# A change to a kernel

A Trainium2 kernel in Tile. Each change is traced through the code before it is run; then its result is given, and at the end why.

## The inputs

From the reference program:

~~~python
D_MODEL = 1024
BATCH = 1
SEQ = 256
DEPTH = 2
N_META = 16
CHUNK = 128
PAD = CHUNK
ROPE_THETA = 10000.0
EPS = 1e-6
LB_FLOOR = 1e-30
RET_HEADS = 4
RET_DK = 128
RET_DV = 256
HG_HEADS = 8
HG_DK = 128
HG_DV = 128
DA_HEADS = 8
DA_DH = 64
DA_DV = 2 * DA_DH
N_BRANCH = 3
BRANCH_WIDTH = 1024
D_FF = 2816
CONV_W = 3
Q_BLOCK = 128
MASK_VALUE = -1e30
RET_QK_W = RET_HEADS * RET_DK
RET_V_W = RET_HEADS * RET_DV
HG_K_W = HG_HEADS * HG_DK
HG_V_W = HG_HEADS * HG_DV
DA_QK_W = DA_HEADS * 2 * DA_DH
DA_V_W = DA_HEADS * DA_DV
IN_SPLITS = (RET_QK_W, RET_QK_W, RET_V_W, RET_V_W, HG_K_W, HG_K_W, HG_V_W, HG_V_W, DA_QK_W, DA_QK_W, DA_V_W, N_BRANCH * D_MODEL)
IN_WIDTH = sum(IN_SPLITS)
F32 = jnp.float32
MLA_HEADS = 4
MLA_Q_RANK = 256
MLA_KV_RANK = 128
MLA_NOPE = 64
MLA_ROPE = 32
MLA_V = 64
CONV_WIDTH = 256
CONV_K = 3
DSA_HEADS = 4
DSA_HEAD_DIM = 64
IDX_HEADS = 8
IDX_DIM = 32
DSA_TOPK_MAX = 256
GLA_HEADS = 4
GLA_DK = 32
GLA_DV = 64
GLA_GATE_RANK = 16
GLA_TAU = 16.0
def setup_inputs(seed=0):
    out = dict(first_inputs(seed))
    for name, value in second_inputs(seed + 1).items():
        if name != "x":
            out[name + "_2"] = value
    return out
def setup_inputs(seed=0):
    import zlib
    import numpy as np
    out = dict(_drawn_inputs(seed))
    spreads = {}
    factors = {'mla_q_norm_g_2': 6.956, 'mla_kv_norm_g_2': 3.991, 'gla_b_gate_2': 2.868}
    for name, (base, spread) in spreads.items():
        noise = np.random.default_rng([zlib.crc32(name.encode()), seed]).standard_normal(out[name].shape)
        drawn = base * np.exp(spread * noise) if base else spread * noise
        out[name] = __import__('jax').numpy.asarray(drawn.astype(out[name].dtype))
    for name, factor in factors.items():
        out[name] = (out[name] * factor).astype(out[name].dtype)
    return out
~~~

## The kernel

This version passes the check below. Parts that the changes do not touch are left out, as marked.

~~~python
import math
from collections import deque
from contextlib import ExitStack
import numpy as np
import concourse.bass as bass
import concourse.tile as tile
from concourse import mybir
from concourse._compat import with_exitstack
F32 = mybir.dt.float32
F32R = mybir.dt.float32r
BF16 = mybir.dt.bfloat16
U8 = mybir.dt.uint8
# ... lines 13 to 16 left out
P = 128
D = 1024
KD = D // P
SEQ = 256
NM = 16
NT = NM + SEQ
DEPTH = 2
DFF = 2816
KF = DFF // P
EPS = 1e-6
NEG = -1e30
LB_FLOOR = 1e-30
THETA = 10000.0
BR1 = (1, 2, 0)
BR2 = (1, 0, 3, 2)
# ... lines 32 to 40 stand in the diff
for _n, _w in (("cq", 256), ("ckv", 128), ("krope", 32), ("cb", 256), ("cc", 256), ("cx", 256),
               ("dq", 256), ("dk", 64), ("dv", 64), ("iq", 256), ("ik", 32), ("iw", 8),
               ("gq", 128), ("gk", 128), ("gv", 256), ("glr", 16), ("gr", 256), ("gate", 4096)):
    IN2[_n] = _o
    _o += _w
LEVELS = (64, 32, 16, 8, 4, 2, 1)
def shape_constants():
    f = np.float32
    t = np.arange(NT, dtype=f)
# ... lines 50 to 55 left out
    same = (q[:, None] // NM) == (q[None, :] // NM)
# ... lines 57 to 67 left out
    cols = np.stack([inv2, sg2, even, 1.0 - even], axis=1)
    c1 = np.concatenate([ident, caus, metam, cda, sda, cre, sre, cols], axis=1).astype(f)
# ... lines 70 to 77 left out
    qq = np.arange(SEQ)
    gap = qq[None, :] - k[:, None]
    d0 = np.where(gap[:, None, :] >= 0, np.exp(lg[None, :, None] * np.maximum(gap, 0)[:, None, :]), 0.0) * sc
    dm = np.zeros((P, 2, SEQ))
# ... lines 82 to 89 left out
VECS = (("nmix", "norm_mix_g"), ("nffn", "norm_ffn_g"), ("nfin", "norm_final_g"), ("lb", "hg_lb"),
        ("sub", "da_subln_g"), ("amix", "attn_norm_g_2"), ("affn", "ffn_norm_g_2"), ("afin", "final_norm_g_2"),
# ... lines 92 to 94 left out
for _n, _w in (("nmix", 16), ("nffn", 16), ("nfin", 8), ("lb", 16), ("sub", 2), ("amix", 16), ("affn", 16),
# ... lines 96 to 101 left out
def weight_plan():
    units, chunks = {}, []
    def unit(key, kind, w, nk, cols):
        nf = sum(c[1] for c in cols)
        step = max(1, CHUNK // nf)
        for k0 in range(0, nk, step):
            n = min(step, nk - k0)
            chunks.append((n, nf, [(c[2] if len(c) > 2 else w, k0, n, c[0], c[1]) for c in cols]))
        units.setdefault(key, []).append((kind, nk, nf, -(-nk // step)))
    def feats(key, w, nk, c0, nf, first_k=False):
        c = c0
        while c < c0 + nf:
            wd = 512 if first_k and c == c0 and nf >= 512 else 256
            unit(key, "k" if wd == 512 else "f", w, nk, [(c, wd)])
            c += wd
    for li in range(DEPTH):
        w = ("w_in", li)
        o = dict(rq=0, rk=512, rv=1024, rg=2048, hq=3072, hf=4096, hi=5120, hg=6144, dq=7168, dk=8192, dv=9216, mg=10240)
        for g in range(2):
            for i, nm in enumerate(("hf", "hq", "hi", "hg")):
                feats((li, nm, g), w, KD, o[nm] + 512 * g, 512, first_k=(g == 0 and i == 0))
        for g in range(2):
            for nm in ("dk", "dq", "dv"):
                feats((li, nm, g), w, KD, o[nm] + 512 * g, 512)
        for nm in ("rk", "rq"):
            feats((li, nm, 0), w, KD, o[nm], 512)
        for g in range(2):
            for nm in ("rv", "rg"):
                feats((li, nm, g), w, KD, o[nm] + 512 * g, 512)
        for i, br in enumerate(BR1):
            for b in BR1[i + (i > 0):i + 2]:
                feats((li, "mg", b), w, KD, o["mg"] + 1024 * b, 1024)
            feats((li, "wb", br), ("w_branch", li, br), KD, 0, 1024)
        for i in range(2):
            unit((li, "wo", i), "k", ("w_out", li), KD, [(512 * i, 512)])
        for j in range(KF // 2):
            wf = ("w_ffn_in", li)
            if j == 0:
                unit((li, "fi", j), "k", wf, KD, [(0, 256), (DFF, 256)])
            else:
# ... lines 142 to 145 left out
    for li in range(DEPTH):
        w = ("w_in_2", li)
        o = IN2
        unit((li, "2a"), "k", w, KD, [(o["iq"], 256), (o["cq"], 256)])
        unit((li, "2misc"), "f", w, KD, [(o["krope"], 32), (o["krope"] + 16, 16), (o["krope"], 16), (o["ik"], 40), (o["glr"], 24)])
        unit((li, "2b"), "f", w, KD, [(o["ckv"], 128), (o["dk"], 128)])
# ... lines 152 to 162 left out
        for i, br in enumerate(BR2):
            for b in BR2[i + (i > 0):i + 2]:
                feats((li, "2gate", b), w, KD, o["gate"] + 1024 * b, 1024)
            for c in (0, 512):
                unit((li, "2wb", br), "f", ("w_branch_2", li, br), 2, [(c, 512)])
# ... lines 168 to 179 left out
def lay_out(x):
# ... lines 181 to 183 left out
    for i, (nk, nf, srcs) in enumerate(chunks):
# ... lines 185 to 194 left out
    xt = xt.reshape(KD, P, NT).transpose(1, 0, 2).reshape(P, -1)
    out = {"ws": ws, "xv": np.concatenate(vec + [xt], axis=1), "cvw": conv.reshape(DEPTH, -1, P).transpose(2, 0, 1)}
    return {n: np.ascontiguousarray(v) for n, v in out.items()}
class Stream:
    def __init__(self, tc, src, chunks, raw_pool, hl_pool, raw_bufs, ahead):
        self.tc, self.nc = tc, tc.nc
        self.src, self.chunks = src, chunks
        self.raw_pool, self.hl_pool = raw_pool, hl_pool
        self.raw_bufs, self.ahead = raw_bufs, ahead
        self.raws, self.parts = {}, {}
        self.small = 4
        self.n_dma = self.n_split = self.n_get = 0
    def _dma(self):
# ... lines 208 to 210 left out
        raw = self.raw_pool.tile([P, BLOCK], F32, name="wraw", tag="wraw")
        for j, (nk, nf, _) in enumerate(self.chunks[i:i + 2]):
# ... lines 213 to 220 left out
    def _split(self):
# ... lines 222 to 227 left out
        raw = self.raws.pop(i)
        h = self.hl_pool.tile([P, nk, nf], F32R, name="wh", tag="wh")
        l = self.hl_pool.tile([P, nk, nf], F32R, name="wl", tag="wl")
        self.nc.scalar.activation(h, raw, AF.Copy)
        self.nc.vector.tensor_tensor(l, raw, h.bitcast(F32), ALU.subtract)
# ... lines 233 to 236 left out
    def get(self):
# ... lines 238 to 241 left out
        return self.parts.pop(i)
class Background:
    def __init__(self):
        self.lanes = [deque(), deque(), deque()]
        self.turn = 0
        self.credit = 0.0
    def add(self, g, lane=0, key=None):
# ... lines 249 to 268 left out
    def need(self, *keys):
        def left():
            return [l for l, q in enumerate(self.lanes) if any(k in keys for k, _ in q)]
# ... lines 272 to 275 left out
def kernel_body(ctx: ExitStack, tc: tile.TileContext, a: dict):
    nc = tc.nc
    V, S, T, G = nc.vector, nc.scalar, nc.tensor, nc.gpsimd
    PSUM = bass.MemoryType.PSUM
    const = ctx.enter_context(tc.tile_pool(name="const", bufs=1))
    rawp = ctx.enter_context(tc.tile_pool(name="rawp", bufs=RAWB))
# ... lines 282 to 290 stand in the diff
        return pools["act"].tile(list(shape), dt, name=name, tag="sm", bufs=24)
    def one(name, shape, dt=F32):
        return pools["act"].tile(list(shape), dt, name=name, tag=name, bufs=1)
    def psm(name, shape):
        return ps_mx.tile(list(shape), F32, name=name, tag="mx")
    tt, ts, stt = V.tensor_tensor, V.tensor_scalar, V.scalar_tensor_tensor
    b1 = ExitStack()
    pools["act"] = b1.enter_context(tc.tile_pool(name="act1", bufs=1))
    xv = const.tile([P, NVEC + KD * NT], F32, name="xv")
    vec, XR = xv[:, 0:NVEC], xv[:, NVEC:].rearrange("p (k t) -> p k t", t=NT)
    c1 = const.tile([P, 3 * P + 4 * NT + 4], F32, name="c1")
    cvw = const.tile([P, DEPTH, 4 * 2 * KF], F32, name="cvw")
    ident = c1[:, 0:P]
    o0 = 3 * P
    cda, sda = c1[:, o0:o0 + NT], c1[:, o0 + NT:o0 + 2 * NT]
    cre, sre = c1[:, o0 + 2 * NT:o0 + 3 * NT], c1[:, o0 + 3 * NT:o0 + 4 * NT]
    ccol = c1[:, o0 + 4 * NT:]
    lmask = const.tile([P, len(LEVELS), P], U8, name="lmask")
    ident_b = const.tile([P, P], BF16, name="ident_b")
    caus_b = const.tile([P, P], BF16, name="caus_b")
    metam_b = const.tile([P, P], BF16, name="metam_b")
# ... lines 312 to 319 stand in the diff
    units, chunks = weight_plan()
    st = Stream(tc, a["ws"], chunks, rawp, hlp, RAWB, AHEAD)
    bg = Background()
    def lin(key, xs, n, evac, nbg=1, each=None, mx=False):
        idx = 0
        for kind, nk, nf, nch in units[key]:
            nft = nf // P
            if kind == "k":
                pss = [ps_lin.tile([P, 512], F32, name="lin", tag="lin") for _ in range(nft)]
                k = 0
                for _ in range(nch):
                    h, l = st.get()
                    for kk in range(h.shape[1]):
                        xh, xl = xs(k)
                        for f in range(nft):
                            hf, lf = h[:, kk, f * P:(f + 1) * P], l[:, kk, f * P:(f + 1) * P]
                            T.matmul(pss[f][:, :n], hf, xh, start=(k == 0), stop=False)
                            T.matmul(pss[f][:, :n], lf, xh, start=False, stop=False)
                            T.matmul(pss[f][:, :n], hf, xl, start=False, stop=(k == nk - 1))
# ... lines 339 to 346 left out
            else:
                chs = [st.get() for _ in range(nch)]
                for f in range(nft):
                    ps = psm("linm", (P, 512)) if mx else ps_lin.tile([P, 512], F32, name="lin", tag="lin")
                    k = 0
                    for h, l in chs:
                        for kk in range(h.shape[1]):
                            xh, xl = xs(k)
                            hf, lf = h[:, kk, f * P:(f + 1) * P], l[:, kk, f * P:(f + 1) * P]
                            T.matmul(ps[:, :n], hf, xh, start=(k == 0), stop=False)
                            T.matmul(ps[:, :n], lf, xh, start=False, stop=False)
                            T.matmul(ps[:, :n], hf, xl, start=False, stop=(k == nk - 1))
# ... lines 359 to 370 left out
    def sigmoid(pairs):
        act_batch([(o, i, AF.Sigmoid) for o, i in pairs])
    def silu(o, i, last):
        if last:
# ... lines 375 to 387 stand in the diff
    def split(h, l, x):
# ... lines 389 to 436 stand in the diff
        nc.sync.dma_start(xv[:, c:e], a["xv"][:, c:e])
        c = e
        if j < 4:
            st._dma()
# ... lines 441 to 444 left out
    lmf = t4("lmf", shape=(P, len(LEVELS), P))
# ... lines 446 to 448 left out
    for i, t in enumerate((ident_b, caus_b, metam_b)):
        V.tensor_copy(t, c1[:, i * P:(i + 1) * P])
    def rope_tile(out, ps, cR, sR, half, scale, q0=0):
        sw = t1("ropesw", shape=(P, NT - q0))
        out, cR, sR = out[:, q0:], cR[:, q0:], sR[:, q0:]
        for b in range(0, P, 2 * half):
            S.activation(sw[b:b + half], ps[b + half:b + 2 * half], AF.Copy, scale=scale)
            S.activation(sw[b + half:b + 2 * half], ps[b:b + half], AF.Copy, scale=scale)
        stt(out, ps, scale, cR, ALU.mult, ALU.mult)
        tt(sw, sw, sR, ALU.mult)
        tt(out, out, sw, ALU.add)
    def v_natural(vT, name):
        res = t4(name, shape=(P, 2, 4, P))
# ... lines 462 to 467 left out
    def mixer1(li, xp):
        q0 = NM - 2 if li + 1 == DEPTH else 0
        R = xp.R
        xp.normalize()
        S.preload_act_table_set(LNEXP)
        if li:
            h0, h1 = vcol("lb", 0, 8), vcol("lb", 8, 8)
# ... lines 475 to 477 left out
            for i, h in enumerate((h0, h1)):
                tt(lbt[:, i], h, m, ALU.subtract)
# ... lines 480 to 484 left out
            ts(lbt[:, 1], lbt[:, 1], LB_FLOOR, None, ALU.max)
        BH = {b: [None, None] for b in range(3)}
        BL = {b: [None, None] for b in range(3)}
        def new_branch(b, g):
            if BH[b][g] is None:
                BH[b][g] = t4(f"bh{b}{g}", F32R)
                BL[b][g] = t4(f"bl{b}{g}", F32R)
# ... lines 492 to 495 left out
        def hgrn(g, f, k, q, vT, gt):
            hs = range(4)
            m0 = 64 * g
            qf = t4("hqf")
            tt(qf, q, f, ALU.mult)
            at0 = t4("hat0", shape=(P, 4, SEQ))
            at1 = t1("hat1", shape=(P, 4, P))
            eb, ebt, o = {1: f}, t4("heb"), 0
            for s in (2, 4, 8, 16, 32, 64, 128):
                nb = (NT if s <= NM else SEQ) // s
                eb[s] = ebt.rearrange("p h t -> p (h t)")[:, o:o + 4 * nb].rearrange("p (h b) -> p h b", h=4)
                o += 4 * nb
# ... lines 508 to 519 left out
            def update(s):
# ... lines 521 to 523 left out
                nb = (NT - o) // (2 * s)
                for x, a0, c in ((k, 0, 1), (qf, s, 0)):
                    xv = x[:, :, o:].rearrange("p h (b c) -> p h b c", c=2 * s)[:, :, :, a0:a0 + s]
                    tt(xv, xv, ev[:, :, :, c:c + 1].to_broadcast([P, 4, nb, s]), ALU.mult)
# ... lines 528 to 579 left out
            for h in hs:
                r0 = m0 + 32 * (h // 2)
# ... lines 582 to 584 left out
            for hp in range(2):
                po = psm("hpo", (P, 2, 2, P))
                r0 = m0 + 32 * hp
# ... lines 588 to 598 left out
        def head_norm(po):
            p, n, w = po.shape
            sq, ms, u, r = t1("fsq", shape=(p, w)), sm("fms", (p, n)), sm("fu", (p, n)), sm("fr", (p, n))
# ... lines 602 to 612 left out
        def finish(dh, dl, x, sg=None, gcol=None):
            if gcol is None:
                o = t1("fg", shape=tuple(x.shape))
                tt(o, x, sg, ALU.mult)
                split(dh, dl, o)
            else:
                S.activation(dh, x, AF.Identity, scale=gcol)
                stt(dl, x, gcol, dh.bitcast(F32), ALU.mult, ALU.subtract)
# ... lines 621 to 692 left out
        def da(g, q, k, vT):
# ... lines 694 to 702 left out
            n0, n1 = NM + P, NT
            W = {}
            def soft(h):
# ... lines 706 to 711 left out
                sums = sm("dsum", (P, 2, 2))
                for m in range(2):
                    r0 = 64 * m
                    ps = psm("dps", (P, n0 + n1))
                    T.matmul(ps[:, 0:n0], q[r0:r0 + 64, h, NM:NM + P], k[r0:r0 + 64, h, 0:n0], start=True, stop=False)
                    T.matmul(ps[:, NM:n0], ident_b, caus_b, start=False, stop=True)
                    T.matmul(ps[:, n0:], q[r0:r0 + 64, h, NM + P:], k[r0:r0 + 64, h, :], start=True, stop=False)
                    T.matmul(ps[:, n0 + n0:], ident_b, caus_b, start=False, stop=True)
                    for i, sl in enumerate((slice(0, n0), slice(n0, n0 + n1))):
                        V.tensor_reduce(nmx[:, m, i:i + 1], ps[:, sl], AX.X, ALU.max, negate=True)
                        S.activation(p[:, m, sl], ps[:, sl], AF.Exp, bias=nmx[:, m, i:i + 1], accum_out=sums[:, m, i:i + 1])
                V.reciprocal(sums, sums)
                ts(sums[:, 1], sums[:, 1], nlam[:, 0:1], None, ALU.mult)
                for i, sl in enumerate((slice(0, n0), slice(n0, n0 + n1))):
                    ts(w[:, j, sl], p[:, 0, sl], sums[:, 0, i:i + 1], None, ALU.mult)
                    stt(w[:, j, sl], p[:, 1, sl], sums[:, 1, i:i + 1], w[:, j, sl], ALU.mult, ALU.add)
            def flip(hp):
                w = W.pop(hp)
                r0 = 64 * g + 32 * hp
                pm = psm("dpm", (P, SEQ))
                wm = t1("dwm", shape=(P, 2, 2, NM))
                for i in range(2):
                    V.tensor_copy(wm[:, i], w[:, :, i * n0:i * n0 + NM])
                    T.matmul(pm[r0:r0 + 32, i * P:(i + 1) * P], wm[:, i].rearrange("p j t -> p (j t)"), ident,
                             start=True, stop=True)
                wtm = t1("dwtm", shape=(P, 2, SEQ))
                for j in range(2):
                    ts(wtm[r0:r0 + 32, j], pm[r0:r0 + 32], ccol[r0:r0 + 32, 2 + j:3 + j], None, ALU.mult)
# ... lines 740 to 749 left out
            def values(hp, wtm, wts):
                r0 = 64 * g + 32 * hp
                po = psm("dpo", (P, 2, 2, P))
                for j in range(2):
                    h, wt = 2 * hp + j, wts[j]
                    for i in range(2):
# ... lines 756 to 758 left out
                        T.matmul(po[:, i, j], wtm[r0:r0 + 32, j, i * P:(i + 1) * P], dvst[r0:r0 + 32], start=False, stop=True)
# ... lines 760 to 779 left out
        def da_meta():
            p = t1("dmp", shape=(P, 2, P))
            nmx, sums = sm("nmx", (P, 2)), sm("dsum", (P, 2))
            for m in range(2):
                r0 = 64 * m
                ps = psm("dps", (P, P))
                T.matmul(ps, dm["q"][r0:r0 + 64].rearrange("p h t -> p (h t)"),
                         dm["k"][r0:r0 + 64].rearrange("p h t -> p (h t)"), start=True, stop=False)
                T.matmul(ps, ident_b, metam_b, start=False, stop=True)
                V.tensor_reduce(nmx[:, m:m + 1], ps, AX.X, ALU.max, negate=True)
                S.activation(p[:, m], ps, AF.Exp, bias=nmx[:, m:m + 1], accum_out=sums[:, m:m + 1])
            V.reciprocal(sums, sums)
            ts(sums[:, 1:2], sums[:, 1:2], nlam[:, 0:1], None, ALU.mult)
            w = t1("dmw", shape=(P, P))
            ts(w, p[:, 0], sums[:, 0:1], None, ALU.mult)
            stt(w, p[:, 1], sums[:, 1:2], w, ALU.mult, ALU.add)
# ... lines 796 to 803 left out
        for g in range(2):
            q, k, vT = (t4(f"d{n}") for n in ("q", "k", "v"))
            lin((li, "dk", g), xp.xs, NT, lambda i, ps: rope_tile(k[:, i], ps, cda, sda, 32, 1.0), 2)
            if q0:
                G.memset(q[:, :, 0:q0], 0.0)
            lin((li, "dq", g), from_t(xp.xs, q0), NT - q0, lambda i, ps: rope_tile(q[:, i], ps, cda, sda, 32, 0.125, q0), 2)
# ... lines 810 to 816 stand in the diff
        lin((li, "rq", 0), from_t(xp.xs, q0), NT - q0, lambda i, ps: rope_tile(rq[:, i], ps, cre, sre, 64, 1.0, q0), 2)
        rvst = one("rvst", [64, 2, P], F32)
        rsg = one("rsg", [P, 2, 4, NM], F32)
        def ret(g, vT, gt, rcd, rcm):
            vn = v_natural(vT, "rvn")
# ... lines 822 to 830 left out
            for j in range(2):
                V.tensor_copy(kmp[:, j, NM * j:NM * j + NM], rk[:, 2 * g + j, 0:NM])
            pm = psm("rpm", (P, 2, SEQ))
            r0 = 32 * g
            for j in range(2):
                T.matmul(pm[r0:r0 + 32, j], kmp[:, j], rq[:, 2 * g + j, NM:], start=True, stop=True)
            atm = t1("ratm", shape=(P, 2, SEQ))
            tt(atm[r0:r0 + 32], pm[r0:r0 + 32], rcm[r0:r0 + 32, 0:2 * SEQ].rearrange("p (a b) -> p a b", b=SEQ), ALU.mult)
            yield
            for j in range(2):
                h = 2 * g + j
                ps = psm("rps", (P, 3 * P))
                T.matmul(ps[:, 0:SEQ], rk[:, h, NM:NM + P], rq[:, h, NM:], start=True, stop=True)
                T.matmul(ps[:, SEQ:], rk[:, h, NM + P:], rq[:, h, NM + P:], start=True, stop=True)
                at = t1("rat", shape=(P, 3 * P))
                tt(at[:, 0:SEQ], ps[:, 0:SEQ], rcd[:, h], ALU.mult)
                tt(at[:, SEQ:], ps[:, SEQ:], rcd[:, h, 0:P], ALU.mult)
                yield
                po = psm("rpo", (P, 2, 2 * P))
                for i in range(2):
                    T.matmul(po[:, i], at[:, i * P:(i + 1) * P], vn[:, 0, 2 * j:2 * j + 2], start=True, stop=False)
                    if i:
                        T.matmul(po[:, i], at[:, SEQ:], vn[:, 1, 2 * j:2 * j + 2], start=False, stop=False)
                    T.matmul(po[:, i], atm[r0:r0 + 32, j, i * P:(i + 1) * P], rvst[r0:r0 + 32], start=False, stop=True)
# ... lines 855 to 858 left out
        def ret_meta(rcm):
            ps = psm("rps", (P, 64))
            km, qm = t1("rkm", shape=(P, 4, NM)), t1("rqm", shape=(P, 4, NM))
            V.tensor_copy(km, rk[:, :, 0:NM])
            V.tensor_copy(qm, rq[:, :, 0:NM])
            T.matmul(ps[0:64], km.rearrange("p h t -> p (h t)"), qm, start=True, stop=True)
            at = t1("rat", shape=(64, 64))
            tt(at, ps[0:64], rcm[0:64, 2 * SEQ:2 * SEQ + 64], ALU.mult)
# ... lines 867 to 871 left out
            pt = psm("fpt", (P, 2, 4, NM))
            for f in range(2):
                T.transpose(pt[:, f].rearrange("p h t -> p (h t)"), o[:, 0, f * P:(f + 1) * P], ident[0:64, 0:64])
            for g in range(2):
                for f in range(2):
# ... lines 877 to 883 stand in the diff
            vT, gt = t4("rv"), t4("rg")
            run_rows((li, "rv", g), vT, 2)
            run_rows((li, "rg", g), gt, 2, t0=q0)
            act_batch([(gt, gt, AF.Silu)])
            for j in range(2):
                for hf in range(2):
                    V.tensor_copy(rsg[:, hf, 2 * g + j], gt[:, 2 * j + hf, 0:NM])
            bg.add(ret(g, vT, gt, rcd, rcm), 1, ("r", g))
        bg.add(ret_meta(rcm), 1, "rm")
        y = [None, None]
        yH, yL = [None, None], [None, None]
        gates = {}
        def gate(b):
            sig = gates[b] = [t4("mg0"), t4("mg1")]
            def ev_g(i, ps):
                S.activation(sig[i // 4][:, i % 4, q0:], ps, AF.Copy)
                if i == KD - 1:
                    sigmoid([(t[:, :, q0:], t[:, :, q0:]) for t in sig])
            lin((li, "mg", b), from_t(xp.xs, q0), NT - q0, ev_g, 3)
        for bi, b in enumerate(BR1):
            for nb in BR1[bi + (bi > 0):bi + 2]:
                gate(nb)
            sig = gates.pop(b)
            if bi == 0:
                y = [t4("y0"), t4("y1")]
            bg.need(*{1: ("hm",), 2: ("dm",), 0: ("rm",)}[b])
            if bi == 2:
                yH = [t4(f"yh{i}", F32R) for i in range(2)]
                yL = [t4(f"yl{i}", F32R) for i in range(2)]
            def ev_b(i, ps):
                sg, yt = sig[i // 4][:, i % 4, q0:], y[i // 4][:, i % 4, q0:]
                if bi == 0:
                    tt(yt, ps, sg, ALU.mult)
                else:
                    tt(sg, ps, sg, ALU.mult)
                    tt(yt, yt, sg, ALU.add)
# ... lines 920 to 926 stand in the diff
                x = XR[:, j, q0:]
                tt(x, x, ps, ALU.add)
                xp2.tile(j, x)
            lin((li, "wo", i), lambda k: (yH[k // 4][:, k % 4, q0:], yL[k // 4][:, k % 4, q0:]), NT - q0, ev_o)
        return xp2
    def ffn1(li, xp, nxt, last):
        R, n = xp.R, xp.n
        xp.normalize()
        hH = [t4(f"fh{i}", F32R) for i in range(6)]
        hL = [t4(f"fl{i}", F32R) for i in range(6)]
        def conv(ps, ft, first):
            u = ps
            c = t1("cc", shape=(P, n))
            if first:
                u = t1("cu", shape=(P, n))
                tt(u, ps, R, ALU.mult)
            w = cvw[:, li]
            S.activation(c, u, AF.Identity, scale=w[:, 88 + ft:89 + ft], bias=w[:, 132 + ft:133 + ft])
            stt(c[:, 1:], u[:, :n - 1], w[:, 44 + ft:45 + ft], c[:, 1:], ALU.mult, ALU.add)
            stt(c[:, 2:], u[:, :n - 2], w[:, ft:ft + 1], c[:, 2:], ALU.mult, ALU.add)
# ... lines 947 to 961 left out
        t0 = n - SEQ if last else 0
        for i in range(2):
            def ev_o(f, ps):
                j = 4 * i + f
                x = XR[:, j, NM if last else 0:]
# ... lines 967 to 1001 stand in the diff
        pi = t1("pos_i", I32, (P, SEQ))
        psrc = a["positions_2"]
        nc.sync.dma_start(pi, bass.AP(tensor=psrc.tensor, offset=psrc.offset, ap=[[0, P], [1, SEQ]]))
        ang, n, r = (t1(f"pos_{x}", shape=(P, SEQ)) for x in "anr")
        V.tensor_copy(ang, pi)
        ts(ang, ang, ccol[:, 0:1], None, ALU.mult)
        big = 1.5 * 2.0 ** 23
        ts(n, ang, 1.0 / (2 * math.pi), big, ALU.mult, ALU.add)
        ts(n, n, -big, None, ALU.add)
# ... lines 1011 to 1013 left out
        stt(r, n, -c_1, ang, ALU.mult, ALU.add)
        stt(r, n, -c_2, r, ALU.mult, ALU.add)
        stt(r, n, -c_3, r, ALU.mult, ALU.add)
        lim = 3.1415925
        ts(r, r, lim, -lim, ALU.min, ALU.max)
        S.activation(n, r, AF.Sin)
        ts(sin2, n, ccol[:, 1:2], None, ALU.mult)
        stt(r, r, -1.0, r, ALU.mult, ALU.max)
        V.memset(hpi, math.pi / 2)
        S.activation(cos2, r, AF.Sin, scale=-1.0, bias=hpi)
    hpi = const.tile([P, 1], F32, name="hpi")
# ... lines 1025 to 1035 left out
    for li in range(DEPTH):
        nc.sync.dma_start(gup[104:120, li], a["gla_w_gate_up_2"][li])
    N2 = SEQ
# ... lines 1039 to 1042 left out
    def mixer2(li, xp):
        R = xp.R
# ... lines 1045 to 1048 left out
        def rows(dst, scale=1.0):
            def ev(i, ps):
                S.activation(dst[:, i], ps, AF.Copy, scale=scale)
            return ev
        def attention(b, scores, m0, m1, vn):
            for hp in range(2):
                po = psm("apo", (P, N2))
                for j in range(2):
                    h = 2 * hp + j
                    ps = psm("aps", (P, 3 * P))
                    for sl, qs, ks, mk, msl in ((slice(0, P), slice(0, P), slice(0, P), m0, slice(0, P)),
                                                (slice(P, 3 * P), slice(P, N2), slice(0, N2), m1,
                                                 slice(3 * P - m1.shape[-1], 3 * P))):
                        for x, (qt, kt) in enumerate(scores(h)):
                            T.matmul(ps[:, sl], qt[:, qs], kt[:, ks], start=(x == 0), stop=False)
                        T.matmul(ps[:, msl], ident_b, mk, start=False, stop=True)
                    p = t1("ap", shape=(P, 3 * P))
                    nmx, sums = sm("anmx", (P, 2)), sm("asum", (P, 2))
                    for i, sl in enumerate((slice(0, P), slice(P, 3 * P))):
                        V.tensor_reduce(nmx[:, i:i + 1], ps[:, sl], AX.X, ALU.max, negate=True)
                        S.activation(p[:, sl], ps[:, sl], AF.Exp, bias=nmx[:, i:i + 1], accum_out=sums[:, i:i + 1])
                    V.reciprocal(sums, sums)
                    for i, sl in enumerate((slice(0, P), slice(P, 3 * P))):
                        ts(p[:, sl], p[:, sl], sums[:, i:i + 1], None, ALU.mult)
# ... lines 1073 to 1084 left out
        iq, cq = w2("iq"), w2("cq")
        ikr, krr, glw = (t1(n, shape=(P, N2)) for n in ("ikr", "krr", "glw"))
        tab = t1("rtab", shape=(P, 2, N2))
        tt(tab[0:64, 0], cos2[0:64], R[0:64], ALU.mult)
        tt(tab[0:64, 1], sin2[0:64], R[0:64], ALU.mult)
        def ev_a(i, ps):
            tt((iq if i < 2 else cq)[:, i % 2], ps, R, ALU.mult)
        lin((li, "2a"), xp.raw, N2, ev_a)
        xp.norm(1)
        def ev_misc(i, ps):
# ... lines 1095 to 1099 left out
            for q in range(4):
                tt(ikr[32 * q:32 * q + 32], ps[64:96], R[64:96], ALU.mult)
            tt(glw[96:128], ps[96:128], R[96:128], ALU.mult)
# ... lines 1103 to 1106 left out
        def indexer():
# ... lines 1108 to 1111 left out
            ts(iw, pi[:, :, 0:8], 1.0 / 16, None, ALU.mult)
            s0, s1 = t1("is0", shape=(P, P)), t1("is1", shape=(P, N2))
            yield
            for h in range(8):
                r0 = 32 * (h % 4)
                ps = psm("ips", (P, 3 * P))
                qt, kt = iq[r0:r0 + 32, h // 4], ikr[r0:r0 + 32]
# ... lines 1119 to 1122 left out
                for i, (dst, sl) in enumerate(((s0, slice(0, P)), (s1, slice(P, 3 * P)))):
                    if h == 0:
                        ts(dst, rl[:, sl], iw[:, i, h:h + 1], None, ALU.mult)
                    else:
                        stt(dst, rl[:, sl], iw[:, i, h:h + 1], dst, ALU.mult, ALU.add)
# ... lines 1128 to 1130 left out
            for x, dst, n in ((s0, sel0, P), (s1, sel1, N2)):
# ... lines 1132 to 1139 left out
                ts(x, x, low, NEG, ALU.not_equal, ALU.mult)
# ... lines 1141 to 1143 left out
        ckv = t1("ckv", shape=(P, N2))
# ... lines 1145 to 1147 left out
        def ev_b(i, ps):
            if i == 0:
                tt(ckv, ps, R, ALU.mult)
            else:
                for q in range(2):
                    tt(dkr[64 * q:64 * q + 64], ps[0:64], R[0:64], ALU.mult)
                tt(dvT[64:128], ps[64:128], R[64:128], ALU.mult)
        lin((li, "2b"), xp.raw, N2, ev_b, each=lambda: xp.norm(1), mx=True)
        bg.add(indexer(), 0, 'ix')
        qh, ql = w2("mqh", F32R), w2("mql", F32R)
        kh, kl = w2("mkh", F32R, 1), w2("mkl", F32R, 1)
        sq = t1("msq", shape=(P, 2, N2))
        tt(sq, cq, cq, ALU.mult)
        sk = t1("msk", shape=(P, N2))
        tt(sk, ckv, ckv, ALU.mult)
        dq = w2("dq")
        lin((li, "2dq"), xp.raw, N2, lambda i, ps: stt(dq[:, i], ps, 0.125, R, ALU.mult, ALU.mult),
            each=lambda: xp.norm(2), mx=True)
        ms = psm("mms", (P, N2))
        for j in range(2):
            T.matmul(ms, ones[:, 2], sq[:, j], start=(j == 0), stop=(j == 1))
        Rq = rsqrt(ms, (P, N2), "mq")
        ms = psm("mms", (P, N2))
        T.matmul(ms, ones[:, 1], sk, start=True, stop=True)
        Rk = rsqrt(ms, (P, N2), "mk")
        for j in range(2):
            gc = vcol("mq", 2 * li + j)
            S.activation(qh[:, j], cq[:, j], AF.Identity, scale=gc)
            stt(ql[:, j], cq[:, j], gc, qh[:, j].bitcast(F32), ALU.mult, ALU.subtract)
        gc = vcol("mkv", li)
        S.activation(kh[:, 0], ckv, AF.Identity, scale=gc)
        stt(kl[:, 0], ckv, gc, kh[:, 0].bitcast(F32), ALU.mult, ALU.subtract)
        tq = t1("mtq", shape=(P, 2, N2))
# ... lines 1181 to 1186 stand in the diff
        lin((li, "2gqk"), xp.xs, N2, ev_g)
        gv, gr = w2("gv"), w2("gr")
        lin((li, "2gv"), xp.xs, N2, rows(gv))
        lin((li, "2gr"), xp.xs, N2, rows(gr))
        sg = w2("gsig")
        sigmoid([(sg, gr)])
        tt(gr, gr, sg, ALU.mult)
        def gla():
# ... lines 1195 to 1197 left out
            ts(z, pz, vcol("gb", li), None, ALU.add)
            stt(e, z, -1.0, z, ALU.mult, ALU.min)
            S.activation(e, e, AF.Exp)
            S.activation(e, e, AF.Ln, bias=1.0)
            stt(z, z, 0.0, e, ALU.min, ALU.subtract)
# ... lines 1203 to 1210 left out
            ts(sb[:, 0:N2], z, 1.0 / 16, None, ALU.mult)
            S.activation(eb[:, 0:N2], sb[:, 0:N2], AF.Exp)
            o, nb = 0, N2
            while nb > 2:
                sv = sb[:, o:o + nb].rearrange("p (b c) -> p b c", c=2)
                tt(sb[:, o + nb:o + nb + nb // 2], sv[:, :, 0], sv[:, :, 1], ALU.add)
                o, nb = o + nb, nb // 2
            S.activation(eb[:, N2:o + nb], sb[:, N2:o + nb], AF.Exp)
# ... lines 1219 to 1224 left out
            for s in (1, 2, 4, 8, 16, 32, 64):
# ... lines 1226 to 1242 left out
                nb = N2 // s
                ev = eb[:, o:o + nb].rearrange("p (b c) -> p b c", c=2)
                o += nb
                for x, a0, c in ((gk, 0, 1), (qf, s, 0)):
                    xv = x.rearrange("p (b c) -> p b c", c=2 * s)[:, :, a0:a0 + s]
                    tt(xv, xv, ev[:, :, c:c + 1].to_broadcast([P, nb // 2, s]), ALU.mult)
# ... lines 1249 to 1255 left out
            for hp in range(2):
# ... lines 1257 to 1268 left out
                ms = psm("gms", (P, N2))
                T.matmul(ms, bo64, s_, start=True, stop=True)
                r = rsqrt(ms, (P, N2), "gr")
                stt(o, o, vcol("gn", li), r, ALU.mult, ALU.mult)
# ... lines 1273 to 1276 left out
        def ev_q(i, ps):
            if i < 2:
                stt(qn[:, i], ps, msc, Rq, ALU.mult, ALU.mult)
# ... lines 1280 to 1316 left out
        def ev_cb(i, ps):
            y = t1("cy", shape=(P, N2))
            wc = [vcol("cw", 6 * li + 2 * j + i) for j in range(3)]
            u = cx[:, i]
            ts(y, u, wc[2], None, ALU.mult)
            stt(y[:, 1:], u[:, :N2 - 1], wc[1], y[:, 1:], ALU.mult, ALU.add)
            stt(y[:, 2:], u[:, :N2 - 2], wc[0], y[:, 2:], ALU.mult, ALU.add)
# ... lines 1324 to 1327 left out
        gates = {}
        def gate(b):
            sig = gates[b] = [w2("mg") for _ in range(4)]
            def ev_gate(i, ps):
                S.activation(half(sig, i), ps, AF.Copy)
                if i == KD - 1:
                    sigmoid([(t, t) for t in sig])
            lin((li, "2gate", b), xp.xs, N2, ev_gate, 2)
        for bi, b in enumerate(BR2):
            for nb in BR2[bi + (bi > 0):bi + 2]:
                gate(nb)
            sig = gates.pop(b)
            if bi == 0:
                y = [w2("y") for _ in range(4)]
            bg.need(b)
            if bi == 3:
                yH = [w2("yh", F32R) for _ in range(4)]
                yL = [w2("yl", F32R) for _ in range(4)]
            def ev_br(i, ps):
                sg, yt = half(sig, i), half(y, i)
                if bi == 0:
                    tt(yt, ps, sg, ALU.mult)
                else:
                    tt(sg, ps, sg, ALU.mult)
                    tt(yt, yt, sg, ALU.add)
# ... lines 1353 to 1359 stand in the diff
                tt(X(j), X(j), ps, ALU.add)
                xp2.tile(j, X(j))
            lin((li, "2wo", i), lambda k: (half(yH, k), half(yL, k)), N2, ev_o)
        return xp2
    gat = con2.tile([P, 4, 3, P], F32, name="gat")
# ... lines 1365 to 1369 left out
    class Output:
        def __init__(self):
            self.acc = t1("nacc", shape=(P, N2))
            self.pt = {}
            self.po = [[psm(f"po{i}{j}", (P, 4, P)) for j in range(2)] for i in range(2)]
        def tile(self, j, x):
            if j == 0:
                S.activation(self.acc, x, AF.Square)
            else:
                sq = t1("xsq", shape=(P, N2))
                S.activation(sq, x, AF.Square)
                tt(self.acc, self.acc, sq, ALU.add)
            xg = t1("xg", shape=(P, N2))
            S.activation(xg, x, AF.Identity, scale=vcol("afin", j))
            for i in range(2):
                T.transpose(self.po[i][j // 4][:, j % 4], xg[:, i * P:(i + 1) * P], ident)
        def finish(self):
            ms = ps_lin.tile([P, 512], F32, name="oms", tag="lin")
            for i in range(2):
                T.matmul(ms[:, i:i + 1], self.acc[:, i * P:(i + 1) * P], ones[:, 0, 0:1], start=True, stop=True)
            r = rsqrt(ms[:, 0:2], (P, 2), "or", lambda n, shape: sm(n, shape))
            for i in range(2):
                for j in range(2):
                    v = t1("ot")
                    if j:
                        S.activation(v, self.po[i][j], AF.Identity, scale=r[:, i:i + 1])
                    else:
                        ts(v, self.po[i][j].rearrange("p a c -> p (a c)"), r[:, i:i + 1], None, ALU.mult)
                    nc.sync.dma_start(a["out"][0, i * P:(i + 1) * P, 512 * j:512 * j + 512], v)
    def ffn2(li, xp, nxt):
        R = xp.R
# ... lines 1401 to 1403 left out
        for j in range(KF // 2):
            gs = {}
            def ev(i, ps):
                if i < 2:
                    g = t1("fg", shape=(P, N2))
                    if j < 2:
                        tt(g, ps, R, ALU.mult)
                    silu(g, g if j < 2 else ps, 2 * j + i == KF - 1)
                    gs[i] = g
                else:
# ... lines 1414 to 1416 left out
                    if j < 2:
                        tt(u, u, R, ALU.mult)
# ... lines 1419 to 1421 left out
        for i in range(2):
            def ev_o(f, ps):
                j = 4 * i + f
                tt(X(j), X(j), ps, ALU.add)
                nxt.tile(j, X(j))
            lin((li, "2fo", i), lambda k: (half(hH, k), half(hL, k)), N2, ev_o)
# ... lines 1428 to 1434 stand in the diff
    import concourse.bacc as bacc
    from concourse.bass_utils import run_bass_kernel_spmd
    nc = bacc.Bacc("TRN2", target_bir_lowering=False, num_devices=1)
    arrays, args = {}, {}
    inputs = {n: np.asarray(v) for n, v in inputs.items()}
# ... lines 1440 to 1446 left out
    args["out"] = nc.dram_tensor("out_0_dram", (1, SEQ, D), F32, kind="ExternalOutput").ap()
# ... lines 1448 to 1451 left out
~~~

## The check

Each version is built for the chip and then run in the instruction-level simulator with its race detector on. The run must end, and the outputs must be finite and agree with the reference within bounds. A version can fail by a data race, a semaphore race, a deadlock, NaN or inf, wrong values, a read of memory that it has not written, or a refusal by the build. The simulator fills memory that was never written with NaN and refuses most reads of bytes that still belong to an earlier tile. Tile gives a tile its slot at its first write; tiles of one tag take their slots in the order in which the code first writes them, while other ready work may be reordered; a deadlock over slots is found when the kernel is built.

## Change 1, to the kernel above

~~~diff
--- before.py
+++ after.py
@@ -32,9 +32,9 @@
 HP = 0
 HPS = 0
 HPE = 200
-RAWB = 3
-AHEAD = 3
-HLB = 5
+RAWB = 2
+AHEAD = 2
+HLB = 4
 LNEXP = "natural_log_exp_and_others"
 IN2 = {}
 _o = 0
@@ -282,9 +282,11 @@
     hlp = ctx.enter_context(tc.tile_pool(name="hlp", bufs=HLB))
     ps_lin = ctx.enter_context(tc.tile_pool(name="ps_lin", bufs=4, space=PSUM))
     ps_mx = ctx.enter_context(tc.tile_pool(name="ps_mx", bufs=4, space=PSUM))
-    pools = {"n4": 23, "n1": 7}
+    pools = {"n4": 20, "n1": 7}
     def t4(name, dt=F32, shape=(P, 4, NT)):
         return pools["act"].tile(list(shape), dt, name=name, tag="t4", bufs=pools["n4"])
+    def x4(name, dt=F32, shape=(P, 4, NT)):
+        return const.tile(list(shape), dt, name=name, tag="x4", bufs=4)
     def t1(name, dt=F32, shape=(P, 512)):
         return pools["act"].tile(list(shape), dt, name=name, tag="t1", bufs=pools["n1"])
     def sm(name, shape, dt=F32):
@@ -312,8 +314,9 @@
     ones = const.tile([P, 3, P], F32, name="ones")
     for i, v in enumerate((D, P, 256)):
         V.memset(ones[:, i], 1.0 / v)
-    eps = const.tile([P, 1], F32, name="eps")
-    V.memset(eps, EPS)
+    eps = const.tile([P, 2], F32, name="eps")
+    V.memset(eps[:, 0:1], EPS)
+    V.memset(eps[:, 1:2], EPS * EPS)
     def vcol(name, i, w=1):
         c = VCOL[name] + i
         return vec[:, c:c + w]
@@ -375,13 +378,13 @@
             act_batch([(o, i, AF.Silu)])
         else:
             S.activation(o, i, AF.Silu)
-    def rsqrt(ms, shape, name, pool=t1):
+    def rsqrt(ms, shape, name, pool=t1, add=EPS):
         u = pool(name + "u", shape=shape)
         r0 = pool(name + "r0", shape=shape)
         r = pool(name + "r", shape=shape)
-        S.activation(u, ms, AF.Ln, bias=eps[:shape[0]])
+        S.activation(u, ms, AF.Ln, bias=eps[:shape[0], 0:1] if add == EPS else eps[:shape[0], 1:2])
         S.activation(r0, u, AF.Exp, scale=-0.5)
-        stt(u, ms, EPS, r0, ALU.add, ALU.mult)
+        stt(u, ms, add, r0, ALU.add, ALU.mult)
         stt(u, u, -0.5, r0, ALU.mult, ALU.mult)
         stt(r, u, 1.5, r0, ALU.add, ALU.mult)
         return r
@@ -389,48 +392,76 @@
         S.activation(h, x, AF.Copy)
         tt(l, x, h.bitcast(F32), ALU.subtract)
     class XPrep:
-        def __init__(self, gname, gi, n):
-            self.g, self.gi, self.n = gname, gi, n
+        def __init__(self, cols, n):
+            self.g, self.n = cols, n
             self.per = 4 if n > SEQ else 2
-            mk = t4 if n > SEQ else t1
-            self.h = [mk(f"xh{i}", F32R, (P, self.per, n)) for i in range(KD // self.per)]
-            self.l = [mk(f"xl{i}", F32R, (P, self.per, n)) for i in range(KD // self.per)]
-            self.h2 = self.l2 = None
             self.acc = t1("xacc", shape=(P, n))
+            self.h = [x4(f"xh{i}", F32R) for i in range(2)]
+            self.l = [x4(f"xl{i}", F32R) for i in range(2)]
             self.x = []
             self.R = None
+            self.done = 0
+        def square(self, acc, j, x, **kw):
+            if j == 0:
+                S.activation(acc, x, AF.Square, **kw)
+            else:
+                sq = t1("xsq", shape=(P, self.n))
+                S.activation(sq, x, AF.Square, **kw)
+                tt(acc, acc, sq, ALU.add)
         def tile(self, j, x):
             self.x.append(x)
-            gc = vcol(self.g, self.gi * KD + j)
             h, l = self.raw(j)
-            S.activation(h, x, AF.Identity, scale=gc)
-            stt(l, x, gc, h.bitcast(F32), ALU.mult, ALU.subtract)
-            if j == 0:
-                S.activation(self.acc, x, AF.Square)
-            else:
-                sq = t1("xsq", shape=(P, self.n))
-                S.activation(sq, x, AF.Square)
-                tt(self.acc, self.acc, sq, ALU.add)
+            S.activation(h, x, AF.Identity, scale=self.g[j])
+            stt(l, x, self.g[j], h.bitcast(F32), ALU.mult, ALU.subtract)
+            self.sums(j, x)
+        def mean(self, acc):
+            ms = psm("xms", (P, self.n))
+            T.matmul(ms, ones[:, 0], acc, start=True, stop=True)
+            return ms
+        def sums(self, j, x):
+            self.square(self.acc, j, x)
             if j == KD - 1:
-                ms = psm("xms", (P, self.n))
-                T.matmul(ms, ones[:, 0], self.acc, start=True, stop=True)
-                self.R = rsqrt(ms, (P, self.n), "xr", t1)
+                self.R = rsqrt(self.mean(self.acc), (P, self.n), "xr", t1)
         def normalize(self):
             mk = t4 if self.n > SEQ else t1
             self.h2 = [mk(f"xn{i}", F32R, (P, self.per, self.n)) for i in range(KD // self.per)]
             self.l2 = [mk(f"xm{i}", F32R, (P, self.per, self.n)) for i in range(KD // self.per)]
-            self.done = 0
         def norm(self, n):
             for j in range(self.done, min(KD, self.done + n)):
                 u = t1("xnu", shape=(P, self.n))
-                stt(u, self.x[j], vcol(self.g, self.gi * KD + j), self.R, ALU.mult, ALU.mult)
+                stt(u, self.x[j], self.g[j], self.R, ALU.mult, ALU.mult)
                 split(*self.xs(j), u)
                 self.done += 1
         def raw(self, k):
-            return self.h[k // self.per][:, k % self.per], self.l[k // self.per][:, k % self.per]
+            return self.h[k // 4][:, k % 4, 0:self.n], self.l[k // 4][:, k % 4, 0:self.n]
         def xs(self, k):
             return self.h2[k // self.per][:, k % self.per], self.l2[k // self.per][:, k % self.per]
-    xp = XPrep("nmix", 0, NT)
+    class XPrep2(XPrep):
+        def __init__(self, g1, g2, n):
+            both = const.tile([P, KD], F32, name="gboth")
+            for j in range(KD):
+                tt(both[:, j:j + 1], g1[j], g2[j], ALU.mult)
+            super().__init__([both[:, j:j + 1] for j in range(KD)], n)
+            self.g1 = g1
+            self.acc, self.acc2 = (const.tile([P, n], F32, name=f"xacc{i}") for i in range(2))
+            self.means = [const.tile([P, n], F32, name=f"xmean{i}") for i in range(2)]
+        def sums(self, j, x):
+            self.square(self.acc, j, x)
+            self.square(self.acc2, j, x, scale=self.g1[j])
+            if j == KD - 1:
+                m1, m2 = self.means
+                ts(m1, self.mean(self.acc), 1.0, None, ALU.mult)
+                stt(m2, m1, EPS, self.mean(self.acc2), ALU.mult, ALU.add)
+        def finish(self):
+            m1, m2 = self.means
+            self.R = rsqrt(m2, (P, self.n), "xr", t1, EPS * EPS)
+        def scale_x(self):
+            r = rsqrt(self.means[0], (P, self.n), "xr", t1)
+            for x, g in zip(self.x, self.g1):
+                stt(x, x, g, r, ALU.mult, ALU.mult)
+    def gains(name, li):
+        return [vcol(name, li * KD + j) for j in range(KD)]
+    xp = XPrep(gains("nmix", 0), NT)
     c = 0
     for j in range(0, KD, 2):
         e = NVEC + (j + 2) * NT
@@ -810,7 +841,7 @@
             run_rows((li, "dv", g), vT, 2)
             bg.add(da(g, q, k, vT), 1, ("d", g))
         bg.add(da_meta(), 1, "dm")
-        rq, rk = t4("rq"), t4("rk")
+        rq, rk = x4("rq"), x4("rk")
         lin((li, "rk", 0), xp.xs, NT, lambda i, ps: rope_tile(rk[:, i], ps, cre, sre, 64, 1.0), 2)
         if q0:
             G.memset(rq[:, :, 0:q0], 0.0)
@@ -877,7 +908,7 @@
                     dh, dl = (x[0][g].rearrange("p (h f) t -> p h f t", f=2)[:, :, f, 0:NM] for x in (BH, BL))
                     finish(dh, dl, pt[:, f, 2 * g:2 * g + 2], rsg[:, f, 2 * g:2 * g + 2])
             yield
-        rcd, rcm = t4("rcd", shape=(P, 4, SEQ)), t4("rcm", shape=(P, 2 * SEQ + 64))
+        rcd, rcm = x4("rcd", shape=(P, 4, SEQ)), x4("rcm", shape=(P, 2 * SEQ + 64))
         nc.sync.dma_start(rcd, a["rc"][:, 0:4 * SEQ].rearrange("p (h q) -> p h q", q=SEQ))
         nc.sync.dma_start(rcm, a["rc"][:, 4 * SEQ:])
         for g in range(2):
@@ -920,7 +951,7 @@
                 if bi == 2:
                     split(yH[i // 4][:, i % 4, q0:], yL[i // 4][:, i % 4, q0:], yt)
             lin((li, "wb", b), lambda k: (BH[b][k // 4][:, k % 4, q0:], BL[b][k // 4][:, k % 4, q0:]), NT - q0, ev_b, 3)
-        xp2 = XPrep("nffn", li, NT - q0)
+        xp2 = XPrep(gains("nffn", li), NT - q0)
         for i in range(2):
             def ev_o(f, ps):
                 j = 4 * i + f
@@ -967,35 +998,18 @@
                 tt(x, x, ps, ALU.add)
                 nxt.tile(j, x)
             lin((li, "fo", i), lambda k: (hH[k // 4][:, k % 4, t0:n], hL[k // 4][:, k % 4, t0:n]), n - t0, ev_o)
-    class FinalNorm:
-        def __init__(self, n):
-            self.n = n
-            self.acc = const.tile([P, n], F32, name="nacc")
-        def tile(self, j, x):
-            if j == 0:
-                S.activation(self.acc, x, AF.Square)
-            else:
-                sq = t1("xsq", shape=(P, self.n))
-                S.activation(sq, x, AF.Square)
-                tt(self.acc, self.acc, sq, ALU.add)
     for li in range(DEPTH):
         xp2 = mixer1(li, xp)
         last = li + 1 == DEPTH
-        xp = FinalNorm(SEQ) if last else XPrep("nmix", li + 1, NT)
+        xp = XPrep2(gains("nfin", 0), gains("amix", 0), SEQ) if last else XPrep(gains("nmix", li + 1), NT)
         ffn1(li, xp2, xp, last)
     b1.close()
-    pools["n1"] = 46
+    pools["n1"] = 37
     con2 = ctx.enter_context(tc.tile_pool(name="con2", bufs=1))
     pools["act"] = ctx.enter_context(tc.tile_pool(name="act2", bufs=1))
     def X(j):
         return XR[:, j, NM:]
-    ms = psm("xms", (P, SEQ))
-    T.matmul(ms, ones[:, 0], xp.acc, start=True, stop=True)
-    R = rsqrt(ms, (P, SEQ), "xr")
-    xp = XPrep("amix", 0, SEQ)
-    for j in range(KD):
-        stt(X(j), X(j), vcol("nfin", j), R, ALU.mult, ALU.mult)
-        xp.tile(j, X(j))
+    xp.finish()
     cos2 = const.tile([P, SEQ], F32, name="cos2")
     sin2 = const.tile([P, SEQ], F32, name="sin2")
     def rotary_tables():
@@ -1181,6 +1195,8 @@
         msc = 96.0 ** -0.5
         stt(tq[:, 0], cos2, msc, Rq, ALU.mult, ALU.mult)
         stt(tq[:, 1], sin2, msc, Rq, ALU.mult, ALU.mult)
+        if li == 0:
+            xp.scale_x()
         gq, gk = (t1(n, shape=(P, N2)) for n in ("gq", "gk"))
         def ev_g(i, ps):
             S.activation((gq, gk)[i], ps, AF.Copy, scale=(32.0 ** -0.5, 1.0)[i])
@@ -1353,7 +1369,7 @@
                 if bi == 3:
                     split(half(yH, i), half(yL, i), yt)
             lin((li, "2wb", b), lambda k: (CH[b][:, k], CL[b][:, k]), N2, ev_br, 2)
-        xp2 = XPrep("affn", li, N2)
+        xp2 = XPrep(gains("affn", li), N2)
         for i in range(2):
             def ev_o(f, ps):
                 j = 4 * i + f
@@ -1428,7 +1444,7 @@
     for li in range(DEPTH):
         xp2 = mixer2(li, xp)
         last = li + 1 == DEPTH
-        xp = Output() if last else XPrep("amix", li + 1, N2)
+        xp = Output() if last else XPrep(gains("amix", li + 1), N2)
         ffn2(li, xp2, xp)
     xp.finish()
 def kernel(**inputs):
~~~

### Trace

1. The diff by hunk.
   - RAWB 3→2, AHEAD 3→2, HLB 5→4: the raw and high/low weight rings shrink.
   - n4 goes 23→20. A new tag "x4" in `const` has 4 slots of 4·272·4 = 4352 bytes.
   - `eps` becomes [P, 2], and its columns hold EPS and EPS·EPS.
   - `rsqrt` gains `add`.
   - `XPrep` takes a list of gain columns, and its raw tiles move to x4.
   - `XPrep2` is new, with const tiles gboth, xacc0/1 and xmean0/1.
   - rq, rk, rcd and rcm move to x4.
   - FinalNorm and the block after `b1.close()` go. n1 goes 46→37.
   - `scale_x` is inserted in mixer2 for li 0.

2. Weight ring. `lin` kind "f" holds `chs = [st.get() for _ in range(nch)]`. Could the held chunks plus the ahead chunks exceed HLB? CHUNK's value and the body of `get` are left out. The printed constants dropped together: 5 slots with 3 ahead leaves 2 to hold, and 4 slots with 2 ahead leaves 2 again. The prologue loop has j = 0, 2, 4, 6 and calls `st._dma()` for `j < 4`, that is twice, and RAWB = 2 covers two raw tiles. Stream receives RAWB and AHEAD as parameters. The ratio of held to free slots is unchanged.

3. x4 turnover, first trip. xp writes xh0, xl0, xh1, xl1, which fills all four slots. In mixer1, `rq, rk = x4(...)` are first written by lin "rk" and lin "rq", and rcd and rcm follow by DMA. Can a raw read of xp come after lin "rk"? The printed lins there (dk, dq, rk, rq) read `xp.xs`, the normalized copy, and so do the later gates. Raw reads belong to the start of the mixer, although the exact lines are left out. The last reads therefore precede the new first writes in program order, and no cycle forms.

4. x4, the next turn. `ret` and `ret_meta` are deferred in lane 1 and read rq, rk, rcd and rcm. The next x4 writers are xp2's tiles in `ev_o` of "wo". Before those, at bi = 2, branch 0 runs `bg.need(... 0: ("rm",))`. The "rm" task was added to lane 1 after both ("r", g) tasks, so if the lane is a queue they all have been issued. Then ffn1's `nxt.tile` takes the four slots again during "fo", after the "fi" units that read xp2. Shapes: rcd is 4·256 words and rcm 576 words, against a slot of 1088 words. All fit.

5. Slices of raw. `self.h[k // 4][:, k % 4, 0:self.n]`, with n = 272, 258 or 256. Writers in `tile` use the same `raw(j)`, so every byte read was written. For k = 7, n = 256 it is h[1], row 3. Columns past n are never read through `raw`.

6. t4 count. Three slots go, while four raw tiles and four ret tiles leave the tag. In ffn1 the new demand is norm 4 + hH/hL 12 = 16. In the gate phase rq, rk, rcd and rcm (4) left against 3 slots removed. A peak in the da phase, when neither group is live, cannot be summed from the printed lines.

7. XPrep2's algebra. The original has y = x·g1·r1 with r1² = 1/(m1+e), then y·g2/sqrt(mean(y²)+e). Put A = mean((x·g1)²). The factor on x·g1·g2 is r1/sqrt(r1²·A+e) = 1/sqrt(A + e·m1 + e²). The code has `stt(m2, m1, EPS, self.mean(self.acc2), ALU.mult, ALU.add)` and then `rsqrt(m2, ..., EPS * EPS)`, with Ln bias column 1 holding EPS². These match. acc2 uses Square with `scale=self.g1[j]`, and ScalarE applies scale before the function, giving (x·g1)². The polish step `stt(u, ms, add, r0, ...)` uses the same add.

8. Operands. `ts(m1, psum, 1.0, ...)` has one PSUM input. The stt has m1 in SBUF and the mean in PSUM, one tensor input from PSUM, which satisfies the Trainium skill's PSUM page rule of at most one. `rsqrt(self.means[0])` reads SBUF, which is legal for both engines. The mean's matmul writes n = 256 fp32, inside a bank.

9. Pool boundary. acc, acc2 and the means live in `const`, so they survive `b1.close()`. `xp.finish()` runs after `pools["act"]` becomes act2, so R lands in the live pool. The base constructor calls `t1("xacc")` for XPrep2 and nothing writes it. A tile takes its slot at first write, so it occupies none. gboth is written column by column for j = 0..7 before `tile` reads it. `vec` is loaded at the start.

10. Does `scale_x` run before a reader of unscaled x? `norm` reads `self.x[j]` with both gains, and must see x before the in-place multiply. The calls are norm(1) after "2a", `each` norm(1) in "2b" and `each` norm(2) in "2dq"; some lines near "2misc" are left out. lin "2gqk" reads `xp.xs` for all eight k. Between tq and "2gqk" the printed code has no norm call, so all eight norms precede `scale_x`. Tile's access tracking orders the WAR.

11. Does `scale_x` run before the residual is used? The residual is `tt(X(j), X(j), ps, ALU.add)` in "2wo", later. `self.x` holds `XR[:, j, NM:]`, the same bytes as X(j), from ffn1's last layer. Scaling by g1·rsqrt(m1+EPS) yields y. For li = 1 it is skipped, and xp is then a plain XPrep, which has no such method.

12. t1 with 37 slots. In ffn2 the new demand is norm 8 and 22 for hH/hL (if that layout holds), plus temporaries. That is 30 plus a few temporaries, under 37. At `scale_x`, live by rough count: norm 8, iq, ikr, krr, glw, dkr, dvT, four m-split tiles, dq, Rq, Rk, tq = 22, plus 3 new, plus a few for the indexer, about 30. Later MLA and GLA peaks stand in omitted lines. One slot more was removed than the raws freed, so this is the weakest place.

13. `eps` with two columns. The printed readers slice `0:1` or `1:2`. head_norm's body is left out, so a direct use of `eps` there cannot be excluded, and nothing printed shows one.

14. Space. Phase 1 gives up 3·4352 = 13056 and gains 17408 plus about 3 KiB net of const; the smaller rings offset that. Phase 2 gives up 9·2048 = 18432 as well. Growth is nil or negative.

15. Weighing. No printed line yields a fault. The riskiest new access is the in-place rewrite of x in `scale_x`. It is closed by its place after every norm call and before `lin((li, "2gqk"), xp.xs, ...)`, with the "2wo" adds later still. The remaining risk is a slot deadlock from n1 = 37 or n4 = 20. The forecast is a pass.

Verdict before the run: it passes the check (chance of passing: 75 in 100).

### Result

The version deadlocked.

~~~text
DeadlockException: Deadlock detected!
Tile y0_4741 (needed by I-4778, InstTensorTensor from kernel.py::947) is waiting for a slot of tag 't4' of pool 'act1' (bufs=20); all of that tag's slots are held by bh00_3889, bh01_4211, bh10_1577, bh11_2409, bh20_2650, bh21_3220, bl00_3890, bl01_4212, bl10_1578, bl11_2410, bl20_2651, bl21_3221, mg0_4091, mg0_4488, mg1_4092, mg1_4489, xm0_166, xm1_167, xn0_164, xn1_165.
Tile lin_4877 (needed by I-4878, InstMatmult from kernel.py::359) is waiting for a slot of tag 'lin' (without tag= or offset=, a tile's tag is its name) of pool 'ps_lin' (bufs=4); all of that tag's slots are held by lin_4753, lin_4779, lin_4815, lin_4841.
Tile wh_4929 (needed by I-4931, InstActivation from kernel.py::231) is waiting for a slot of tag 'wh' (without tag= or offset=, a tile's tag is its name) of pool 'hlp' (bufs=4); all of that tag's slots are held by wh_4805, wh_4811, wh_4867, wh_4873.
Tile wraw_4933 (needed by I-4934, InstDMACopy from kernel.py::219) is waiting for a slot of tag 'wraw' (without tag= or offset=, a tile's tag is its name) of pool 'rawp' (bufs=2); all of that tag's slots are held by wraw_4809, wraw_4871.
If the tiles on a line above must be live at the same time, raise bufs= for their tag or give some of them another tag.
  line 1464, in kernel: with tile.TileContext(nc) as tc:
~~~

## Trying a fix

Tile y0_4741 finds all 20 slots of tag 't4' held: twelve bh/bl tiles, four mg tiles, four xn/xm tiles. At `bi == 0`, `gate(nb)` has run for both entries of `BR1[0:2]`. The first `tt(yt, ps, sg, ALU.mult)` needs y0, then y1, while the mg tiles wait for their branches, xn/xm for the third gate and bh/bl for the "wb" products. That is 12 + 4 + 4 + 2 = 22. The line `pools = {"n4": 20, "n1": 7}` sets the fault off. The stuck lin, wh and wraw lines most likely follow from the blocked evacuation. A repair must supply two more slots; raising n4 keeps the x4 move and adds no dependence of y on the deferred `ret_meta`.

~~~diff
--- before.py
+++ after.py
@@ -283,5 +283,5 @@
     ps_lin = ctx.enter_context(tc.tile_pool(name="ps_lin", bufs=4, space=PSUM))
     ps_mx = ctx.enter_context(tc.tile_pool(name="ps_mx", bufs=4, space=PSUM))
-    pools = {"n4": 20, "n1": 7}
+    pools = {"n4": 22, "n1": 7}
     def t4(name, dt=F32, shape=(P, 4, NT)):
         return pools["act"].tile(list(shape), dt, name=name, tag="t4", bufs=pools["n4"])
~~~

With 22 slots y0 and y1 both get one, so branch 1's "wb" can finish and release four bh/bl tiles and two mg tiles; yH and yL come once xn/xm are free. The cost is 8704 bytes more in act1, still one t4 slot below the original n4 and likely covered by the smaller weight rings. What the deadlock may hide is the second phase with n1 = 37, whose peaks rest on left-out lines. A pass is likelier than not. Chance of passing: 76 in 100.

The patched version passed the check.

The run confirms that 22 slots of t4 are enough to build and pass, and that n1 = 37, the forecast's open risk, holds; the patched version was not run on a chip. For the check the patch cures the fault: `y0` and `y1` get slots of their own. It gives up two of the three t4 slots the change saved, 8704 bytes; the x4 move stays. That the smaller rings cover this was a guess about left-out lines. The try's "A repair must supply two more slots" asks for one too many by the printed lines, and its 22 tiles are not all live at once. At `bi == 0`, `ev_b` reads branch 1's mg0 last at `i == 3`, and `y1` is first written at `i == 4`, so `y1` can take that slot. By this count 21 slots would do; that number was not run.

## Why change 1 failed

A tile's first write waits until a slot of its tag is free, and a slot comes free only after the last use of the tile that holds it. So a tag needs as many slots as there are tiles already written and still to be used, by work that cannot run ahead of that write, at the fullest first write, together with the tile being written, here `y0`. The message and the lines from `gate` to `ev_b` give that count: the 20 holders and `y0`, 21 in all. The 20 slots are one too few, and 23 slots are two more than that count.

On a chip. The build stops while the instructions are being ordered, so no program exists and nothing reaches a chip.

The trace in hindsight. Step 6 went wrong. It says "In the gate phase rq, rk, rcd and rcm (4) left against 3 slots removed", and takes those four as part of the old peak. It moved on to the da phase and called that peak one that cannot be summed. Yet the demand at the `y0` write could be counted from print: `new_branch`, the two calls of `gate` at `bi == 0`, and the gates that still read `xp.xs`. The old 23 slots left room for only two more tiles there, so four live ret tiles could not have been in that peak.

Step 15 named a slot deadlock "from n1 = 37 or n4 = 20" as the remaining risk but ranked it below a pass. Its "No printed line yields a fault" is false by that count. Step 12 put the weakest place in t1, but the patched version passes with n1 = 37 unchanged.

Step 2 closed on "The ratio of held to free slots is unchanged". By its own figures that is false: 2 held against 3 ahead became 2 against 2, and only the number left to hold stayed the same. The patched version passes with the smaller rings.

To carry over. When a change lowers the slots of a tag because some tiles moved elsewhere, list the tiles live at each first write in that tag, such as that of the accumulator `y0`, including every prefetched pair. Tiles moved out lower that peak only if they were live in it.
